# A change to a kernel

A Trainium2 kernel in raw Bass. Each change is traced through the code before it is run; then its result is given, and at the end why.

## The inputs

From the reference program:

~~~python
D_MODEL = 1024
BATCH = 1
SEQ = 256
DEPTH = 1
HEAD_DIM = 64
NSA_HEADS = 8
NSA_KV_GROUPS = 2
NSA_HPG = NSA_HEADS // NSA_KV_GROUPS
NSA_WIDTH = NSA_HEADS * HEAD_DIM
NSA_KV_COLS = NSA_KV_GROUPS * HEAD_DIM
FOX_HEADS = 8
FOX_WIDTH = FOX_HEADS * HEAD_DIM
CMP_BLOCK = 32
CMP_STRIDE = 16
CMP_HIDDEN = 256
SEL_BLOCK = 64
SEL_TOPN = 16
SEL_Q_BLOCK = 32
WINDOW = 512
Q_BLOCK = 128
N_EXPERTS = 32
TOP_K = 4
D_FF = D_MODEL
SWIGLU_LIMIT = 7.0
SWIGLU_ALPHA = 1.702
RMS_EPS = 1e-6
NEG_INF = -1e30
FORCED_SCORE = 1e9
S1 = NSA_WIDTH
S2 = S1 + 6 * NSA_KV_COLS
S3 = S2 + 3 * NSA_HEADS
S4 = S3 + 3 * FOX_WIDTH
S5 = S4 + FOX_HEADS
D_IN = S5 + 2 * D_MODEL
kernel_name = 'hybrid_nsa_fox_moe_block'
~~~

The reference program's inputs, by name, type and shape:

~~~text
x: float32 [1, 256, 1024]
g_attn: float32 [1, 1024]
w_in: float32 [1, 1024, 4896]
qn_nsa: float32 [1, 64]
kn_cmp: float32 [1, 64]
kn_sel: float32 [1, 64]
kn_win: float32 [1, 64]
pos_cmp_k: float32 [1, 32, 64]
w_ck1: float32 [1, 2048, 256]
b_ck1: float32 [1, 256]
w_ck2: float32 [1, 256, 64]
b_ck2: float32 [1, 64]
pos_cmp_v: float32 [1, 32, 64]
w_cv1: float32 [1, 2048, 256]
b_cv1: float32 [1, 256]
w_cv2: float32 [1, 256, 64]
b_cv2: float32 [1, 64]
b_nsa_gate: float32 [1, 24]
qn_fox: float32 [1, 64]
kn_fox: float32 [1, 64]
b_forget: float32 [1, 8]
w_up_nsa: float32 [1, 512, 1024]
w_up_fox: float32 [1, 512, 1024]
b_merge: float32 [1, 2048]
w_out: float32 [1, 1024, 1024]
g_mlp: float32 [1, 1024]
w_router: float32 [1, 1024, 32]
b_router: float32 [1, 32]
w_e_gate: float32 [1, 32, 1024, 1024]
b_e_gate: float32 [1, 32, 1024]
w_e_up: float32 [1, 32, 1024, 1024]
b_e_up: float32 [1, 32, 1024]
w_e_down: float32 [1, 32, 1024, 1024]
b_e_down: float32 [1, 32, 1024]
~~~

## The kernel

This version passes the check below. Parts that the changes do not touch are left out, as marked.

~~~python
from contextlib import ExitStack
import concourse.bass as bass
from concourse import mybir
ALU = mybir.AluOpType
ACT = mybir.ActivationFunctionType
F32 = mybir.dt.float32
F32R = mybir.dt.float32r
I32 = mybir.dt.int32
AX = mybir.AxisListType
P = 128
T = 256
NT = T // P
# ... lines 13 to 16 left out
HN = 8
G = 2
HF = 8
NC = 16
CMP_BLOCK, CMP_STRIDE = 32, 16
E = 32
C = 64
ROUNDS = T // C
# ... lines 25 to 28 left out
LIMIT, SWISH = 7.0, 1.702
RING = (3, 4, 5)
EX_ORDER = (7, 3, 6, 4, 5, 0, 1, 2)
EX_SLOTS = len(EX_ORDER)
IN_HEADS = EX_SLOTS
STEPS = 4
# ... lines 35 to 41 left out
def build(nc, a, out):
    with ExitStack() as ctx:
        def sb(name, shape, dt=F32):
            return ctx.enter_context(nc.sbuf_tensor(name, shape, dt))
        def sem(name):
            return ctx.enter_context(nc.semaphore(name))
        banks = [ctx.enter_context(nc.psum_tensor(f"bank{i}", [P, 512], F32)) for i in range(4)]
        bank45 = ctx.enter_context(nc.psum_tensor("bank45", [P, 2, 512], F32))
        bank67 = ctx.enter_context(nc.psum_tensor("bank67", [P, 2, 512], F32))
        PJ = [banks[0], banks[1]]
# ... lines 52 to 57 stand in the diff
        ring = sb("ring", [P, EX_SLOTS, 4096])
        spare = sb("spare", [P, 2, 4096])
        x = sb("x", [P, NT, D])
        with ExitStack() as parts:
            oT_hi = parts.enter_context(nc.sbuf_tensor("oT_hi", [P, 4, 2, T], F32R))
        xn = sb("xn", [P, NT, D])
        rows = ring[:, 7, :]
        with ExitStack() as parts:
            oT_lo = parts.enter_context(nc.sbuf_tensor("oT_lo", [P, 4, 2, T], F32R))
        with ExitStack() as parts:
            parts.enter_context(nc.sbuf_tensor("expert_rows", [P, 1536], F32))
            bias_parts = parts.enter_context(nc.sbuf_tensor("bias_parts", [P, 2, 512], F32R))
        OT_PLACE = (0, 3, 1, 2)
        heads = sb("heads", [P, 7200])
# ... lines 72 to 80 left out
        ident = sb("ident", [P, P])
        causal = sb("causal", [P, T])
        upto = sb("upto", [P, P])
        before = upto
# ... lines 85 to 94 left out
        total_i = sb("total_i", [1, 3], I32)
# ... lines 96 to 128 left out
        e_g, e_sig, e_u, e_h, e_y = (hb(2560 + 512 * i) for i in range(5))
        e_hT = hb(5120).rearrange("p (k h s) -> p k h s", h=2, s=C)
# ... lines 131 to 146 left out
        gate = sm_(48, "p (t n) -> p t n", t=NT)
# ... lines 148 to 176 left out
        hotT = work[:, 896:1152].rearrange("p (t q) -> p t q", t=NT)
        combT = work[0:E, 1152:1408].rearrange("p (t q) -> p t q", t=NT)
        logits = work[:, 1472:1536].rearrange("p (t e) -> p t e", t=NT)
        x_in = [sem(f"x_in{t}") for t in range(NT)]
        vec_in, small_in, ebias_in, bdown_in, out_sent = map(sem, (
            "vec_in", "small_in", "ebias_in", "bdown_in", "out_sent"))
        gain_rows_in, kv_lead_in, w_c2_in, w_r_in = map(sem, ("gain_rows_in", "kv_lead_in", "w_c2_in", "w_r_in"))
        gain_turned, gain_kept = sem("gain_turned"), sem("gain_kept")
        ring_in = [sem(f"ring_in{i}") for i in range(EX_SLOTS)] + [sem("in_heads")]
        spare_in = [sem(f"spare_in{i}") for i in range(2)]
        vrow_set, pool_step, consts_made = map(sem, ("vrow_set", "pool_step", "consts_made"))
        mean_made, inv_made = sem("mean_made"), sem("inv_made")
        order_made = sem("order_made")
        v_step, a_step, v_loop_step = sem("vector_step"), sem("scalar_step"), sem("vector_loop_step")
        vec_turned, vec_kept = sem("vec_turned"), sem("vec_kept")
        xn_made, xn_turned, hT_made = sem("xn_made"), sem("xn_turned"), sem("hT_made")
        hT_hi_made, hT_lo_made = sem("hT_hi_made"), sem("hT_lo_made")
        hi_made, chunk_used = sem("hi_made"), sem("chunk_used")
        lo_made, lo_made_v = sem("low_made_by_gpsimd"), sem("low_made_by_vector")
        proj_done, proj_read_a, proj_read_v = sem("proj_done"), sem("proj_read_a"), sem("proj_read_v")
        gates_kept, gates_tanh, f_abs, f_exp, f_ln, f_neg = map(sem, (
            "gates_kept", "gates_tanh", "f_abs", "f_exp", "f_ln", "f_neg"))
        f_summed, f_placed = sem("f_summed"), sem("f_placed")
        kv_turned, blk_made, hid_done, hid_in, hid_tanh, hid_made, hid_rows, hid_turned = map(sem, (
            "kv_turned", "blk_made", "hid_done", "hid_in", "hid_tanh", "hid_made", "hid_rows", "hid_turned"))
        ck_done, ck_kept, ck_turned, ck_ready = map(sem, ("ck_done", "ck_kept", "ck_turned", "ck_ready"))
        turned, kept_a, kept_v = sem("turned"), sem("kept_a"), sem("kept_v")
        cs_done, cs_max, cs_exp, cp_made, cp_turned, cpT_made = map(sem, (
            "cs_done", "cs_max", "cs_exp", "cp_made", "cp_turned", "cpT_made"))
        s_done, s_max, p_made, p_scaled, p_turned, pT_made, o_done = map(sem, (
            "s_done", "s_max", "p_made", "p_scaled", "p_turned", "pT_made", "o_done"))
        merge_done, merge_made = sem("merge_done"), sem("merge_made")
        oT_hi_made, oT_lo_made, up_done, y_made, yT_hi_made, yT_lo_made, out_used, out_done = map(sem, (
            "oT_hi_made", "oT_lo_made", "up_done", "y_made", "yT_hi_made", "yT_lo_made", "out_used",
            "out_done"))
        squared, xn_ready, summed, lg_moved, lg_exp, comb_made = map(sem, ("squared", "xn_ready", "summed", "lg_moved", "lg_exp", "comb_made"))
        lg_done, sel_made, pos_done, route_made, comb_turned, combT_made = map(sem, (
            "lg_done", "sel_made", "pos_done", "route_made", "comb_turned", "combT_made"))
        hot_made, gathered, ex_made = sem("hot_made"), sem("gathered"), sem("ex_made")
        bias_hi_made, bias_made, sel_ready, gain_in = map(sem, ("bias_hi_made", "bias_made", "sel_ready", "gain_in"))
        last_half, load_counted = sem("last_out_half"), sem("load_counted")
        hotw_made, hotw_turned, hotT_made = sem("hotw_made"), sem("hotw_turned"), sem("hotT_made")
        half_done = {m: sem(f"expert_{m}_half_done") for m in ("gate", "up", "down")}
        mat_done = {m: sem(f"expert_{m}_done") for m in ("gate", "up", "down")}
        g_made, sig_made, up_read, eh_made, eh_turned, ehT_made = map(sem, (
# ... lines 222 to 227 stand in the diff
            + [([k[:, t] for t in range(NT)], kT, gain_of(row)) for k, kT, row in ((ks_tok, ksT, R_KS), (kw_tok, kwT, R_KW))]
        N_WIDE = len(WIDE)
        UNITS = [(fk_tok, fkT, 2 * i, gain_of(R_KF)) for i in range(4)] \
            + [(fq_tok, fqT, 2 * i, scaled[:, 20:21]) for i in range(4)]
        N_UNITS = N_WIDE + len(UNITS)
# ... lines 233 to 260 left out
        view, arrives, n_in = {}, {}, [0] * (EX_SLOTS + 1)
        for name, pieces, k, n in BLOCKS:
            s = slot_of[name]
            place = heads if s == IN_HEADS else ring[:, s, :]
# ... lines 265 to 311 left out
        def wait_block(eng, name):
            s, v = arrives[name]
            eng.wait_ge(ring_in[s], v)
        BODY = [("gate", 0, 0), ("down", 0, 1), ("down", 1, 1), ("gate", 1, 0), ("up", 0, 0), ("up", 1, 0)]
        HEAD = [("gate", 0), ("gate", 1), ("up", 0), ("up", 1)]
        def ex_place(m, h, u, first=False):
            if first:
# ... lines 319 to 324 stand in the diff
            return ap.unsqueeze(2).to_broadcast([ap.shape[0], ap.shape[1], n])
        @block.sync
        def _(sp):
            for t in range(NT):
                sp.dma_start(x[:, t, :], a["x"][0, P * t:P * t + P, :]).then_inc(x_in[t], 16)
            def load(name, pieces):
                for u, (src, c0, w) in enumerate(pieces):
                    part = slice(DH * u, DH * u + DH) if name == "up_nsa" else slice(0, P)
                    sp.dma_start(view[name][part, :, c0:c0 + w], src).then_inc(ring_in[slot_of[name]], 16)
# ... lines 334 to 336 left out
            sp.dma_start(view["kv"][:, 4:8, :], w_in[:, 4:8, C_KV:C_KV + 512]).then_inc(ring_in[slot_of["kv"]], 16)
# ... lines 338 to 356 left out
            def source(m, h, e):
                src = a[ex_src[m]][0, bass.ds(e, 1)] if not isinstance(e, int) else a[ex_src[m]][0, e:e + 1]
                return src.rearrange("o (h p k) n -> h p (o k n)", h=2, p=P)[h]
            def load_half(m, h, e, place):
                s = EX_ORDER[place % EX_SLOTS]
# ... lines 362 to 368 stand in the diff
                    for user in ex_freed[ex_place(m, h, 0, True)]:
                        sp.wait_ge(*user)
                    load_half(m, h, 0, ex_place(m, h, 0, True))
            def expert_body(base, u, last=False):
                it = base + u
                if isinstance(it, int):
                    e, e_before, now, prev = it, it - 1, it, it - 1
                else:
                    e = sp.snap(sp.to_reg(it & (E - 1)), min_val=0, max_val=E - 1)
                    e_before = sp.snap(sp.to_reg((it - 1) & (E - 1)), min_val=0, max_val=E - 1)
                    now, prev = sp.to_reg(it), sp.to_reg(it - 1)
                freed_by = [(half_done["up"], prev), (mat_done["up"], prev), (half_done["gate"], now),
                            (half_done["down"], prev), (mat_done["down"], prev), (mat_done["gate"], now)]
                for i, (m, h, back) in enumerate(BODY):
                    if last and m == "gate":
                        continue
                    place = ex_place(m, h, u - back)
                    first = isinstance(it, int) and it == 1
                    if first and place < EX_SLOTS:
                        for user in ex_freed[place]:
                            sp.wait_ge(*user)
                    elif first and (m, h) == ("up", 0):
                        sp.wait_ge(half_done["gate"], 1)
                    else:
                        sp.wait_ge(*freed_by[i])
                    load_half(m, h, e_before if back else e, place)
# ... lines 395 to 413 left out
            for u in range(1, STEPS):
                expert_body(0, u)
            with sp.Fori(STEPS, E - STEPS, STEPS) as base:
                for u in range(STEPS):
                    expert_body(base, u)
            sp.wait_ge(route_made, 1)
            total = sp.value_load(total_i[0:1, 0:1], min_val=E, max_val=ROUNDS * E)
            last_step = sp.value_load(total_i[0:1, 1:2], min_val=E - 1, max_val=ROUNDS * E - 1)
            more = sp.value_load(total_i[0:1, 2:3], min_val=0, max_val=ROUNDS * E - E)
            last_base = sp.snap(sp.to_reg(more + (E - STEPS)), min_val=E - STEPS, max_val=ROUNDS * E - STEPS)
            with sp.If(total > E):
                with sp.Fori(E - STEPS, last_base, STEPS) as base:
# ... lines 426 to 443 stand in the diff
            def step(ins):
                n[0] += 1
                ins.then_inc(pool_step, 1)
                pool.wait_ge(pool_step, n[0])
            nc.gpsimd.memset(vrow, 1.0).then_inc(vrow_set, 1)
            step(nc.gpsimd.memset(minus_half, -0.5))
            step(nc.gpsimd.memset(ident[:, :], 0.0))
            nc.gpsimd.affine_select(out=ident[:, :], in_=ident[:, :], compare_op=ALU.not_equal, fill=1.0,
                                    base=0, pattern=[[-1, P]], channel_multiplier=1).then_inc(consts_made, 1)
            step(nc.gpsimd.memset(ones[:, :], 1.0))
            nc.gpsimd.affine_select(out=upto[:, :], in_=ones[:, :], compare_op=ALU.is_ge, fill=0.0,
                                    base=0, pattern=[[1, P]], channel_multiplier=-1)
            step(nc.gpsimd.iota(causal[:, :], pattern=[[1, T]], base=0, channel_multiplier=0,
                                allow_small_or_imprecise_dtypes=True))
            nc.gpsimd.affine_select(out=causal[:, :], in_=causal[:, :], compare_op=ALU.is_ge, fill=NEG,
                                    base=P, pattern=[[-1, T]], channel_multiplier=1)
# ... lines 460 to 468 left out
            step(nc.gpsimd.affine_select(out=cmask[:, :, :], in_=cmask[:, :, :], compare_op=ALU.is_ge, fill=0.0,
                                         base=1 - CMP_BLOCK, pattern=[[P, NT], [-CMP_STRIDE, NC]], channel_multiplier=1))
            step(nc.gpsimd.iota(cneg[:, :, :], pattern=[[0, NT], [CMP_STRIDE, NC]], base=CMP_BLOCK - 1, channel_multiplier=0,
                                allow_small_or_imprecise_dtypes=True))
            nc.gpsimd.affine_select(out=cneg[:, :, :], in_=cneg[:, :, :], compare_op=ALU.is_ge, fill=NEG,
                                    base=1 - CMP_BLOCK, pattern=[[P, NT], [-CMP_STRIDE, NC]], channel_multiplier=1)
# ... lines 475 to 488 left out
            step(nc.gpsimd.affine_select(out=own_head[:, :], in_=own_head[:, :], compare_op=ALU.is_ge, fill=0.0,
                                         base=0, pattern=[[-NC, HN]], channel_multiplier=1))
            nc.gpsimd.affine_select(out=own_head[:, :], in_=own_head[:, :], compare_op=ALU.is_ge, fill=0.0,
                                    base=NC - 1, pattern=[[NC, HN]], channel_multiplier=-1)
# ... lines 493 to 509 left out
        def _(act):
            n = [0]
            def step(ins):
                n[0] += 1
                ins.then_inc(a_step, 1)
                act.wait_ge(a_step, n[0])
# ... lines 516 to 527 left out
            def keep_high_tile(t, j):
                act.wait_ge(hT_made, 2 * t + j + 1)
                k, q = slice(4 * j, 4 * j + 4), slice(P * t, P * t + P)
                nc.scalar.activation(hT_hi[:, k, q], hT[:, k, q], ACT.Copy).then_inc(hT_hi_made, 1)
            def keep_high_lead(k):
                act.wait_ge(kv_lead_in, 16)
                nc.scalar.activation(w_hi[:, k, :], view["kv"][:, k, :], ACT.Copy).then_inc(hi_made, 1)
# ... lines 535 to 548 left out
            for i in range(12):
# ... lines 550 to 569 left out
                elif b == 1:
                    nc.scalar.activation(vw[:, t], ps[:, 128:256].rearrange("p (g d) -> p g d", g=G), ACT.Copy)
                    nc.scalar.activation(gates[:, t], ps[:, 256:288], ACT.Copy).then_inc(gates_kept, 1)
                    nc.scalar.activation(sq[i % 2][:, 0:P], ps[:, 0:128], ACT.Square).then_inc(proj_read_a, 1)
                    if t == 1:
                        act.wait_ge(gates_kept, 2)
                        nc.scalar.activation(gate[:, :, :], gates[:, :, 0:24], ACT.Tanh, scale=0.5).then_inc(gates_tanh, 1)
# ... lines 577 to 581 left out
                elif b == 5:
                    nc.scalar.activation(fv[:, t], ps[:, :].rearrange("p (h d) -> p h d", h=HF), ACT.Copy).then_inc(proj_read_a, 1)
# ... lines 584 to 588 left out
            def keep_unit_a(n):
                act.wait_ge(turned, n + 1)
                if n < N_WIDE:
                    _, dst, gain = WIDE[n]
                    ins = nc.scalar.activation(dst, TB[0][:, 0:T], ACT.Copy, scale=gain)
                else:
                    _, dst, h0, gain = UNITS[n - N_WIDE]
# ... lines 596 to 615 left out
            def keep_high_o(mix):
                act.wait_ge(o_done, mix + 1)
                for j in range(2):
                    nc.scalar.activation(oT_hi[:, OT_PLACE[2 * mix + j]], OB[j].rearrange("p (k t) -> p k t", k=2),
                                         ACT.Copy).then_inc(oT_hi_made, 1)
# ... lines 621 to 634 left out
            for c in range(KD):
# ... lines 636 to 639 left out
                nc.scalar.activation(yT_hi[:, c, :], yT[:, c, :], ACT.Copy).then_inc(yT_hi_made, 1)
            for kk in range(3, KD):
# ... lines 642 to 646 left out
                if kk == 5:
                    act.wait_ge(ebias_in, 16 * 8)
                    nc.scalar.activation(bias_hi, e_bias[:, :, :], ACT.Copy).then_inc(bias_hi_made, 1)
# ... lines 650 to 660 left out
            def keep_hot(done):
                act.wait_ge(hotw_turned, done)
                nc.scalar.activation(hotT, bank45[:, 1, 0:T].rearrange("p (t q) -> p t q", t=NT), ACT.Copy).then_inc(hotT_made, 1)
            def keep_y(done):
                act.wait_ge(mat_done["down"], done)
                nc.scalar.activation(e_y, banks[3][:, :], ACT.Copy).then_inc(y_kept, 1)
            def expert(it, first):
                if not first:
                    keep_hot(it)
                    keep_y(it)
                act.wait_ge(g_made, it + 1)
                nc.scalar.activation(e_sig, e_g, ACT.Sigmoid, scale=SWISH).then_inc(sig_made, 1)
            expert(0, True)
            act.wait_ge(route_made, 1)
            total = act.value_load(total_i[0:1, 0:1], min_val=E, max_val=ROUNDS * E)
            for u in range(1, STEPS):
                expert(u, False)
            with act.Fori(STEPS, total, STEPS) as base:
# ... lines 679 to 685 stand in the diff
            def step(ins):
                n[0] += 1
                ins.then_inc(v_step, 1)
                dve.wait_ge(v_step, n[0])
            n_inv = [0]
            def inv_rms(dst, src, width):
                nc.vector.tensor_scalar(dst, src, 1.0 / width, EPS, ALU.mult, ALU.add).then_inc(mean_made, 1)
# ... lines 693 to 697 left out
            def keep_hT_tile(gain_col, bank_list, base, t):
                for j in range(2):
                    dve.wait_ge(xn_turned, base + 2 * t + j + 1)
# ... lines 701 to 707 left out
            nc.vector.tensor_copy(vcol[:, R_GA:R_GA + KD], TB[0][:, 0:KD]).then_inc(gain_kept, 1)
# ... lines 709 to 728 left out
            def head_mean(i, n_heads):
# ... lines 730 to 732 left out
                nc.vector.tensor_scalar(rrq[:, 0:n_heads], ssq[:, 0:n_heads], 1.0 / DH, EPS, ALU.mult, ALU.add).then_inc(mean_made, 1)
# ... lines 734 to 750 left out
            def make_blocks(v):
                dve.wait_ge(kv_turned, v + 1)
                tb = TB[v].rearrange("p (g t) -> p g t", g=G)
                for par in range(2):
                    lo = 64 * par
                    for half in range(2):
# ... lines 757 to 760 left out
                        dst = blk[v][lo:lo + 64, 8 * half:8 * half + 8, :, 0:NC - 1].rearrange("p m g i -> p g i m")
# ... lines 762 to 810 left out
            nc.vector.scalar_tensor_tensor(out=hflat, in0=hid_b, scalar=1.0, in1=hid_a, op0=ALU.add, op1=ALU.mult).then_inc(hid_made, 1)
            head_scale(7, 0, HF, fk_tok[:, 1, :, 0:DH])
            dve.wait_ge(f_summed, 1)
            nc.vector.tensor_tensor(before[:, :], upto[:, :], ident[:, :], ALU.subtract).then_inc(order_made, 1)
            nc.vector.tensor_copy(b_router, OB[0][:, 32:64])
            nc.vector.tensor_copy(fk_tok[:, :, :, DH], OB[0][:, 0:16].rearrange("p (t h) -> p t h", t=NT)).then_inc(f_placed, 1)
# ... lines 817 to 824 left out
            nc.vector.tensor_scalar(ck_r[0:NC, :], ck_ss[0:NC, :], 1.0 / DH, EPS, ALU.mult, ALU.add).then_inc(mean_made, 1)
# ... lines 826 to 841 left out
            def keep_unit(n):
                dve.wait_ge(turned, n + 1)
                if n < N_WIDE:
                    _, dst, gain = WIDE[n]
                    ins = nc.vector.tensor_scalar(dst, TB[1][:, 0:T], gain, None, ALU.mult)
                else:
                    _, dst, h0, gain = UNITS[n - N_WIDE]
# ... lines 849 to 882 left out
            def row_max(i, u):
# ... lines 884 to 890 left out
                nc.vector.tensor_tensor_reduce(sm[u][:, P:384], S[u][:, P:384], mask[:, :], scale, -NEG * 2,
                                               ALU.add, ALU.min, nmx[:, u, 1:2]).then_inc(s_max, 1)
            def keep_pT(m):
                dve.wait_ge(p_turned, m + 1)
                nc.vector.tensor_copy(prT[m % 2], TB[m % 2][:, 0:384]).then_inc(pT_made, 1)
# ... lines 896 to 933 left out
            for c in range(KD):
# ... lines 935 to 940 left out
                nc.vector.tensor_tensor(yT[:, c, :], yT[:, c, :], tmp_up, ALU.add).then_inc(y_made, 1)
# ... lines 942 to 956 left out
            for m in range(2):
                nc.vector.scalar_tensor_tensor(out=bias_parts[:, m, :], in0=bias_hi[:, m, :], scalar=less_hi[:, 0:1],
                                               in1=e_bias[:, m, :], op0=ALU.mult, op1=ALU.add).then_inc(bias_made, 1)
# ... lines 960 to 964 left out
            def mean_of(t):
                nc.vector.tensor_scalar(rr[:, t:t + 1], ss[:, t:t + 1], 1.0 / D, EPS, ALU.mult, ALU.add).then_inc(mean_made, 1)
# ... lines 967 to 999 left out
            nc.vector.tensor_tensor(chosen, above[:, :, :], count, ALU.add).then_inc(sel_made, 1)
# ... lines 1001 to 1010 left out
            for t in range(NT):
                nc.vector.scalar_tensor_tensor(out=hot[:, t, :, :], in0=slot_no[:, :].unsqueeze(1).to_broadcast([P, 2, C]), scalar=1.0,
                                               in1=above[:, t, 0:2].unsqueeze(2).to_broadcast([P, 2, C]),
                                               op0=ALU.add, op1=ALU.is_equal).then_inc(hot_made, 1)
# ... lines 1015 to 1017 left out
            for t in range(NT):
                last = nc.vector.tensor_tensor(rt[:, :, :, t], above[:, t, :].unsqueeze(1).to_broadcast([P, ROUNDS, E]),
                                               col(round_off[:, :], E), ALU.add)
            for t in range(NT):
                last = nc.vector.tensor_copy(rt[:, :, :, 2 + t], comb[:, t, :].unsqueeze(1).to_broadcast([P, ROUNDS, E]))
            step(last)
            dve.wait_ge(load_counted, 1)
            step(nc.vector.tensor_reduce(tot[:, 0:1], S[1][:, 0:E], AX.X, ALU.max))
            step(nc.vector.tensor_scalar(tot[:, 1:2], tot[:, 0:1], float(C), None, ALU.is_gt))
            for r in range(2, ROUNDS):
                step(nc.vector.scalar_tensor_tensor(out=tot[:, 1:2], in0=tot[:, 0:1], scalar=float(C * r), in1=tot[:, 1:2],
                                                    op0=ALU.is_gt, op1=ALU.add))
            step(nc.vector.tensor_scalar(tot[:, 2:3], tot[:, 1:2], float(E), float(E), ALU.mult, ALU.add))
# ... lines 1031 to 1037 stand in the diff
                    ins.then_inc(v_loop_step, 1)
                    dve.wait_ge(v_loop_step, it * CHAIN + k[0])
                rv = route[:, :].rearrange("p (s j) -> p s j", j=4)
                rcols = rv[:, it:it + 4, :] if isinstance(it, int) else rv[:, bass.ds(it, 4), :]
# ... lines 1042 to 1048 stand in the diff
                            j = 4 * (2 + i) + t
                            last = nc.vector.tensor_scalar(hot[:, t, i, :], slot_no[:, :], now[:, j:j + 1], None, ALU.is_equal)
                        last.then_inc(hot_made, 1)
                if not first:
                    dve.wait_ge(hotw_turned, it)
                for t in range(NT):
# ... lines 1055 to 1067 stand in the diff
                chain(nc.vector.scalar_tensor_tensor(out=e_u, in0=e_u, scalar=1.0, in1=e_g, op0=ALU.add, op1=ALU.mult))
                dve.wait_ge(sig_made, it + 1)
                nc.vector.tensor_tensor(e_h.rearrange("q (k p) -> q p k", k=4), e_u.rearrange("q (p k) -> q p k", k=4),
                                        e_sig.rearrange("q (p k) -> q p k", k=4), ALU.mult).then_inc(eh_made, 1)
                assert k[0] == CHAIN
            def keep_hT(done):
                dve.wait_ge(eh_turned, done)
                nc.vector.tensor_copy(e_hT, bank45[:, 0, :].rearrange("p (k h s) -> p k h s", h=2, s=C)).then_inc(ehT_made, 1)
            def next_sel(it, u):
                e1 = (it + 1) & (E - 1)
                sel = sel_cols[:, :, e1:e1 + 1] if isinstance(e1, int) else sel_cols[:, :, bass.ds(e1, 1)]
                dve.wait_ge(half_done["up"], it)
                nc.vector.tensor_copy(e_sel[:, (u + 1) % 2, :].rearrange("p (h s) -> p h s", h=2),
                                      sel.to_broadcast([P, 2, C])).then_inc(sel_ready, 1)
            def keep_x(i, u):
                if u % 2 == 0:
                    dst, c = ex_tail, 4
                else:
                    dst, c = ex_lead[((u + 1) // 2) % 2], 0
                dve.wait_ge(gathered, i + 2)
                nc.vector.tensor_tensor(dst, banks[0][:, :].rearrange("p (k s) -> p k s", s=2 * C),
                                        col(gain_m[:, c:c + 4], 2 * C), ALU.mult).then_inc(ex_made, 1)
            def add_rows(i):
                for j in range(4):
                    t, h = j // 2, j % 2
                    dve.wait_ge(spread_done, i * 4 + j + 1)
                    ins = nc.vector.tensor_tensor(x[:, t, 512 * h:512 * h + 512], x[:, t, 512 * h:512 * h + 512],
                                                  bank67[:, j % 2, :], ALU.add)
                    ins.then_inc(added if t == 0 else rows_added, 1)
            dve.wait_ge(gain_in, 16)
            keep_x(-1, -1)
            dve.wait_ge(comb_turned, 1)
            nc.vector.tensor_copy(combT, bank45[0:E, 1, T:2 * T].rearrange("p (t q) -> p t q", t=NT)).then_inc(combT_made, 1)
            expert(0, 0, True)
            dve.wait_ge(route_made, 1)
# ... lines 1103 to 1113 stand in the diff
            def turn_rows(src, t, bank_list):
                for j in range(2):
                    for k in range(4):
                        c = P * (4 * j + k)
                        last = nc.tensor.transpose(bank_list[2 * t + j][:, P * k:P * k + P], src[:, t, c:c + P], ident[:, :])
                    last.then_inc(xn_turned, 1)
            pe.wait_ge(consts_made, 1)
            for _ in range(10):
                mm(OB[0][:, 0:P], ident[:, :], ident[:, :], start=True, stop=True)
            pe.wait_ge(gain_rows_in, 16)
            nc.tensor.transpose(TB[0][:, 0:KD], vrow[0:KD, :], ident[0:KD, 0:KD]).then_inc(gain_turned, 1)
# ... lines 1125 to 1160 left out
            nc.tensor.transpose(TB[0][:, 0:R_ALL], vrow[:, :], ident[0:R_ALL, 0:R_ALL]).then_inc(vec_turned, 1)
# ... lines 1162 to 1186 left out
            nc.tensor.transpose(S[0][:, P:2 * P], hid_a, ident[:, :]).then_inc(hid_turned, 1)
# ... lines 1188 to 1192 left out
            mm(OB[0][:, 8:16], upto[:, :], fb[:, 1, :], start=False, stop=True).then_inc(f_summed, 1)
# ... lines 1194 to 1210 left out
            def turn_heads(n):
# ... lines 1212 to 1216 left out
                else:
                    src, dst, h0, gain = UNITS[n - N_WIDE]
# ... lines 1219 to 1397 left out
            def keep_warm(n, bank=S[0]):
                for _ in range(n):
                    mm(bank[:, 0:P], ident[:, :], ones[:, :], start=True, stop=True)
# ... lines 1401 to 1403 left out
            mm(TB[1][:, 0:E], before[:, :], chosen[:, 0, :], start=True, stop=True)
            mm(TB[1][:, E:2 * E], ones[:, :], chosen[:, 0, :], start=True, stop=False)
            mm(TB[1][:, E:2 * E], before[:, :], chosen[:, 1, :], start=False, stop=True).then_inc(pos_done, 1)
            mm(S[1][:, 0:E], ones[:, :], chosen[:, 0, :], start=True, stop=False)
            mm(S[1][:, 0:E], ones[:, :], chosen[:, 1, :], start=False, stop=True).then_inc(load_counted, 1)
            def gather(n, half, newest):
                if newest:
                    pe.wait_ge(hot_made, n)
                for k in range(4):
                    c = P * (4 * half + k)
                    for t in range(NT):
# ... lines 1415 to 1428 stand in the diff
                    mm(bank[:, :], e_sel[:, u % 2, :], bias_parts[:, (m == "up") * 1, :], start=True, stop=False)
                for k in range(4):
                    kk = 4 * h + k
                    for half in range(2):
                        last = mm(bank[C * half:C * half + C, :], lhs(kk), w[:, k, 512 * half:512 * half + 512],
                                  start=(kk == 0 and m == "down"), stop=(kk == KD - 1))
                last.then_inc((half_done, mat_done)[h][m], 1)
            def scatter(i, t, biases=False):
                if biases and t == 0:
                    pe.wait_ge(combT_made, 1)
                    pe.wait_ge(bdown_in, 16)
                if t == 0:
                    pe.wait_ge(y_kept, i + 1)
                    pe.wait_ge(hotT_made, i + 1)
                    if not (isinstance(i, int) and i == 0):
                        pe.wait_ge(rows_added, i * 2)
                for h in range(2):
                    if t == 1:
                        pe.wait_ge(added, i * 2 + h + 1)
                    if biases:
                        mm(bank67[:, h, :], combT[:, t, :], b_down[:, 512 * h:512 * h + 512], start=True, stop=False)
                    mm(bank67[:, h, :], hotT[C * h:C * h + C, t, :], e_y[C * h:C * h + C, :], start=not biases, stop=True).then_inc(spread_done, 1)
            def x_of(u):
                c = C * (u % 2)
                return lambda kk: (ex_lead[(u // 2) % 2][:, kk, c:c + C] if kk < 4 else ex_tail[:, kk - 4, c:c + C])
            def h_of(kk):
                return e_hT[:, kk % 4, kk // 4, :]
            def turn_hot(done):
                pe.wait_ge(hotw_made, done)
                for t in range(NT):
                    last = nc.tensor.transpose(bank45[:, 1, P * t:P * t + P], hotw[:, t, :, :].rearrange("p u s -> p (u s)"), ident[:, :])
                last.then_inc(hotw_turned, 1)
            def turn_h(done):
                pe.wait_ge(eh_made, done)
# ... lines 1463 to 1495 stand in the diff
            pe.wait_ge(comb_made, 1)
            for t in range(NT):
                last = nc.tensor.transpose(bank45[0:E, 1, T + P * t:T + P * t + P], comb[:, t, :], ident[:, :])
            last.then_inc(comb_turned, 1)
            pe.wait_ge(bias_made, 2)
            keep_warm(2)
            expert(0, 0, True)
            pe.wait_ge(route_made, 1)
            total = pe.value_load(total_i[0:1, 0:1], min_val=E, max_val=ROUNDS * E)
            last_step = pe.value_load(total_i[0:1, 1:2], min_val=E - 1, max_val=ROUNDS * E - 1)
            for u in range(1, STEPS):
                expert(0, u)
            more = pe.value_load(total_i[0:1, 2:3], min_val=0, max_val=ROUNDS * E - E)
            last_base = pe.snap(pe.to_reg(more + (E - STEPS)), min_val=E - STEPS, max_val=ROUNDS * E - STEPS)
            with pe.Fori(STEPS, last_base, STEPS) as base:
# ... lines 1511 to 1526 stand in the diff
        'w_e_down', 'b_e_down']
def kernel(**inputs):
    import numpy as _np
    import concourse.bacc as _bacc
    from concourse import mybir as _mybir
# ... lines 1532 to 1542 left out
~~~

## The check

Each version is built for the chip and then run in the instruction-level simulator with its race detector on. The run must end, and the outputs must be finite and agree with the reference within bounds. A version can fail by a data race, a semaphore race, a deadlock, NaN or inf, wrong values, a read of memory that it has not written, or a refusal by the build. The simulator fills memory that was never written with NaN and refuses most reads of bytes that still belong to an earlier tile.

## Change 1, to the kernel above

~~~diff
--- before.py
+++ after.py
@@ -52,6 +52,7 @@
         S = [banks[2], banks[3]]
         TB = [bank45[:, 0, :], bank45[:, 1, :]]
         OB = [bank67[:, 0, :], bank67[:, 1, :]]
+        LAST_BANKS = [OB, [banks[1], banks[2]]]
         with ExitStack() as parts:
             w_hi, w_lo = (parts.enter_context(nc.sbuf_tensor(n, [P, KD, 512], F32R)) for n in ("w_hi", "w_lo"))
             hT_hi, hT_lo = (parts.enter_context(nc.sbuf_tensor(n, [P, KD, T], F32R)) for n in ("hT_hi", "hT_lo"))
@@ -222,6 +223,7 @@
             "g_made", "sig_made", "up_read", "eh_made", "eh_turned", "ehT_made"))
         y_kept, spread_done, added, rows_added = map(sem, (
             "y_kept", "spread_done", "added", "rows_added"))
+        last_down, last_spread, last_added = sem("last_down_half"), sem("last_spread"), sem("last_added")
         def gain_of(r):
             return vcol[:, r:r + 1]
         WIDE = [([q_tok[:, t, i] for t in range(NT)], qT[:, i, :], scaled[:, 16 + i:17 + i]) for i in range(4)] \
@@ -319,6 +321,9 @@
                 return HEAD.index((m, h))
             i = [(bm, bh) for bm, bh, _ in BODY].index((m, h))
             return len(BODY) * (u + BODY[i][2]) - 2 + i
+        LEFT_OUT = [ex_place("gate", h, 0) for h in range(2)]
+        def left_out(place):
+            return sum(place > left and (place - left) % EX_SLOTS == 0 for left in LEFT_OUT)
         fills = len(BODY) * STEPS // EX_SLOTS
         ex_src = {"gate": "w_e_gate", "up": "w_e_up", "down": "w_e_down"}
         def col(ap, n):
@@ -362,7 +367,7 @@
                 sp.dma_start(ring[:, s, :], source(m, h, e)).then_inc(ring_in[s], 16)
             def load_spares():
                 for h in range(2):
-                    sp.dma_start(spare[:, h, :], source("gate", h, E - 1)).then_inc(spare_in[h], 16)
+                    sp.dma_start(spare[:, h, :], source("gate", h, E - STEPS)).then_inc(spare_in[h], 16)
             def expert_head(first, end):
                 for m, h in HEAD[first:end]:
                     sp.wait_ge(vrow_set, 1)
@@ -426,18 +431,18 @@
                     for u in range(STEPS):
                         expert_body(base, u)
             for u in range(STEPS):
-                expert_body(last_base, u, u == STEPS - 1)
+                expert_body(last_base, u, u == 0)
             sp.wait_ge(mat_done["up"], last_step)
             load_half("down", 0, E - 1, ex_place("down", 0, STEPS - 1))
             sp.wait_ge(half_done["gate"], total)
             load_half("down", 1, E - 1, ex_place("down", 1, STEPS - 1))
-            for t in range(NT):
-                if t == 0:
-                    sp.wait_ge(added, total + total)
-                else:
-                    sp.wait_ge(rows_added, total + total)
-                sp.dma_start(out[0, P * t:P * t + P, :], x[:, t, :]).then_inc(out_sent, 16)
-            sp.wait_ge(out_sent, 32)
+            xo = x[:, :, :].rearrange("p t (h c n) -> p t h c n", h=2, c=2)
+            for c in range(2):
+                for t in range(NT):
+                    sp.wait_ge(last_added, 2 * NT * c + 2 * t + 2)
+                    dst = out[0, P * t:P * t + P, :].rearrange("p (h c n) -> p h c n", h=2, c=2)
+                    sp.dma_start(dst[:, :, c, :], xo[:, t, :, c, :]).then_inc(out_sent, 16)
+            sp.wait_ge(out_sent, 64)
         @block.gpsimd
         def _(pool):
             n = [0]
@@ -679,7 +684,9 @@
                 for u in range(STEPS):
                     expert(base + u, False)
             keep_hot(total)
-            keep_y(total)
+            for c in range(2):
+                act.wait_ge(last_down, c + 1)
+                nc.scalar.activation(e_y[:, 256 * c:256 * c + 256], banks[3][:, 256 * c:256 * c + 256], ACT.Copy).then_inc(y_kept, 1)
         @block.vector
         def _(dve):
             n = [0]
@@ -1031,7 +1038,7 @@
             nc.vector.tensor_scalar(tot[:, 3:4], tot[:, 2:3], -1.0, None, ALU.add)
             step(nc.vector.tensor_scalar(tot[:, 4:5], tot[:, 2:3], -float(E), None, ALU.add))
             nc.vector.tensor_copy(total_i[:, :], tot[0:1, 2:5]).then_inc(route_made, 1)
-            def expert(it, u, first):
+            def expert(it, u, first, last=False):
                 k = [0]
                 def chain(ins):
                     k[0] += 1
@@ -1042,7 +1049,8 @@
                 chain(nc.vector.tensor_copy(now.rearrange("p (s j) -> p s j", j=4), rcols))
                 if not first:
                     keep_hT(it)
-                keep_x(it, u)
+                if not last:
+                    keep_x(it, u)
                 if u % 2 == 0:
                     for t in range(NT):
                         for i in range(2):
@@ -1055,13 +1063,23 @@
                     last = nc.vector.tensor_scalar(hotw[:, t, :, :], slot_no[:, :].unsqueeze(1).to_broadcast([P, 2, C]),
                                                    now[:, t:t + 1], now[:, 2 + t:3 + t], ALU.is_equal, ALU.mult)
                 last.then_inc(hotw_made, 1)
-                if not first:
+                if not first and not last:
                     next_sel(it, u)
                 dve.wait_ge(mat_done["gate"], it + 1)
                 nc.vector.tensor_scalar(e_g, banks[1][:, :], LIMIT, None, ALU.min).then_inc(g_made, 1)
                 if not first:
                     add_rows(it - 1)
                 dve.wait_ge(mat_done["up"], it + 1)
+                if last:
+                    dve.wait_ge(sig_made, it + 1)
+                    for i in range(2):
+                        rows_u, rows_g, rows_s, up = (w.rearrange("q (p k) -> q p k", k=4)[:, :, 2 * i:2 * i + 2]
+                                                      for w in (e_u, e_g, e_sig, banks[2][:, :]))
+                        step(nc.vector.tensor_scalar(rows_u, up, LIMIT, -LIMIT, ALU.min, ALU.max))
+                        step(nc.vector.scalar_tensor_tensor(out=rows_u, in0=rows_u, scalar=1.0, in1=rows_g, op0=ALU.add, op1=ALU.mult))
+                        nc.vector.tensor_tensor(e_h.rearrange("q (k p) -> q p k", k=4)[:, :, 2 * i:2 * i + 2], rows_u, rows_s,
+                                                ALU.mult).then_inc(eh_made, 1)
+                    return
                 nc.vector.tensor_scalar(e_u, banks[2][:, :], LIMIT, -LIMIT, ALU.min, ALU.max).then_inc(up_read, 1)
                 dve.wait_ge(up_read, it + 1)
                 dve.wait_ge(g_made, it + 1)
@@ -1103,11 +1121,24 @@
             total = dve.value_load(total_i[0:1, 0:1], min_val=E, max_val=ROUNDS * E)
             for u in range(1, STEPS):
                 expert(u, u, False)
-            with dve.Fori(STEPS, total, STEPS) as base:
+            more = dve.value_load(total_i[0:1, 2:3], min_val=0, max_val=ROUNDS * E - E)
+            last_base = dve.snap(dve.to_reg(more + (E - STEPS)), min_val=E - STEPS, max_val=ROUNDS * E - STEPS)
+            with dve.Fori(STEPS, last_base, STEPS) as base:
                 for u in range(STEPS):
                     expert(base + u, u, False)
-            keep_hT(total)
-            add_rows(dve.value_load(total_i[0:1, 1:2], min_val=E - 1, max_val=ROUNDS * E - 1))
+            for u in range(STEPS):
+                expert(last_base + u, u, False, u == STEPS - 1)
+            for i in range(2):
+                dve.wait_ge(eh_turned, total + i)
+                nc.vector.tensor_copy(e_hT[:, 2 * i:2 * i + 2], bank45[:, 0, 256 * i:256 * i + 256].rearrange(
+                    "p (k h s) -> p k h s", h=2, s=C)).then_inc(ehT_made, 1)
+            for c in range(2):
+                for t in range(NT):
+                    for h in range(2):
+                        dve.wait_ge(last_spread, 2 * NT * c + 2 * t + h + 1)
+                        o = 512 * h + 256 * c
+                        nc.vector.tensor_tensor(x[:, t, o:o + 256], x[:, t, o:o + 256], LAST_BANKS[t][h][:, 256 * c:256 * c + 256],
+                                                ALU.add).then_inc(last_added, 1)
         @block.tensor
         def _(pe):
             mm = nc.tensor.matmul
@@ -1415,14 +1446,14 @@
                         last = mm(banks[0][:, P * k:P * k + P], xn[:, t, c:c + P], hot[:, t, :, :].rearrange("p u s -> p (u s)"),
                                   start=(t == 0), stop=(t == NT - 1))
                 last.then_inc(gathered, 1)
-            def product(m, h, bank, lhs, it, base, u, first=False, kept=False, left_out=0):
-                if kept:
+            def product(m, h, bank, lhs, it, base, u, first=False, in_last=False):
+                place = ex_place(m, h, u, first)
+                if in_last and place in LEFT_OUT:
                     pe.wait_ge(spare_in[h], 16)
                     w = spare[:, h, :].rearrange("p (k n) -> p k n", k=4)
                 else:
-                    place = ex_place(m, h, u, first)
-                    s, nth = EX_ORDER[place % EX_SLOTS], place // EX_SLOTS + 1
-                    pe.wait_ge(ring_in[s], n_in[s] + 16 * (nth - left_out) + base * (16 * fills // STEPS))
+                    s, nth = EX_ORDER[place % EX_SLOTS], place // EX_SLOTS + 1 - (left_out(place) if in_last else 0)
+                    pe.wait_ge(ring_in[s], n_in[s] + 16 * nth + base * (16 * fills // STEPS))
                     w = ring[:, s, :].rearrange("p (k n) -> p k n", k=4)
                 if h == 0 and m != "down":
                     pe.wait_ge(sel_ready, it + 1)
@@ -1463,33 +1494,33 @@
                 for k in range(4):
                     last = nc.tensor.transpose(bank45[:, 0, P * k:P * k + P], e_h[:, P * k:P * k + P], ident[:, :])
                 last.then_inc(eh_turned, 1)
-            def expert(base, u, first=False, last=False):
+            def expert(base, u, first=False, in_last=False):
                 it = base + u
                 if u % 2 == 0:
                     pe.wait_ge(ex_made, it + 1)
                 if not first:
                     pe.wait_ge(g_made, it)
-                product("gate", 0, banks[1], x_of(u), it, base, u, first, last)
+                product("gate", 0, banks[1], x_of(u), it, base, u, first, in_last)
                 if not first:
                     turn_h(it)
                 if u % 2 == 0:
                     gather(None, 1, False)
-                else:
+                elif not (in_last and u == STEPS - 1):
                     gather(it + 3, 0, True)
                 if not first:
                     turn_hot(it)
                     pe.wait_ge(ehT_made, it)
-                    product("down", 0, banks[3], h_of, it - 1, base, u - 1)
-                    product("down", 1, banks[3], h_of, it - 1, base, u - 1)
+                    product("down", 0, banks[3], h_of, it - 1, base, u - 1, False, in_last)
+                    product("down", 1, banks[3], h_of, it - 1, base, u - 1, False, in_last)
                 if u % 2 == 0:
                     pe.wait_ge(ex_made, it + 2)
-                product("gate", 1, banks[1], x_of(u), it, base, u, first, last)
+                product("gate", 1, banks[1], x_of(u), it, base, u, first, in_last)
                 if not first:
                     scatter(it - 1, 0, isinstance(it, int) and it == 3)
-                product("up", 0, banks[2], x_of(u), it, base, u, first)
+                product("up", 0, banks[2], x_of(u), it, base, u, first, in_last)
                 if not first:
                     scatter(it - 1, 1, isinstance(it, int) and it == 3)
-                product("up", 1, banks[2], x_of(u), it, base, u, first)
+                product("up", 1, banks[2], x_of(u), it, base, u, first, in_last)
             pe.wait_ge(xn_ready, 1)
             keep_warm(3)
             gather(2, 0, True)
@@ -1511,16 +1542,44 @@
                 for u in range(STEPS):
                     expert(base, u)
             for u in range(STEPS):
-                expert(last_base, u, False, u == STEPS - 1)
+                expert(last_base, u, False, True)
             pe.wait_ge(g_made, total)
-            keep_warm(10, banks[1])
-            turn_h(total)
-            turn_hot(total)
-            pe.wait_ge(ehT_made, total)
-            product("down", 0, banks[3], h_of, None, total, -1)
-            product("down", 1, banks[3], h_of, None, total, -1, left_out=1)
-            scatter(last_step, 0)
-            scatter(last_step, 1)
+            keep_warm(6, banks[1])
+            for i in range(2):
+                pe.wait_ge(eh_made, total + i)
+                for k in range(2 * i, 2 * i + 2):
+                    last = nc.tensor.transpose(bank45[:, 0, P * k:P * k + P], e_h[:, P * k:P * k + P], ident[:, :])
+                last.then_inc(eh_turned, 1)
+                if i == 0:
+                    turn_hot(total)
+            w_last = []
+            for h in range(2):
+                place = ex_place("down", h, STEPS - 1)
+                s, nth = EX_ORDER[place % EX_SLOTS], place // EX_SLOTS + 1 - left_out(place)
+                w_last.append((s, n_in[s] + 16 * nth + last_base * (16 * fills // STEPS)))
+            for c in range(2):
+                for i in range(2):
+                    if c == 0:
+                        pe.wait_ge(ehT_made, total + i)
+                    for h in range(2):
+                        s, v = w_last[h]
+                        if c == 0 and i == 0:
+                            pe.wait_ge(ring_in[s], v)
+                        w = ring[:, s, :].rearrange("p (k n) -> p k n", k=4)
+                        for k in range(2 * i, 2 * i + 2):
+                            for half in range(2):
+                                o = 512 * half + 256 * c
+                                last = mm(banks[3][C * half:C * half + C, 256 * c:256 * c + 256], h_of(4 * h + k), w[:, k, o:o + 256],
+                                          start=(i == 0 and h == 0 and k == 0), stop=(i == 1 and h == 1 and k == 3))
+                last.then_inc(last_down, 1)
+            pe.wait_ge(hotT_made, total)
+            pe.wait_ge(rows_added, last_step + last_step)
+            for c in range(2):
+                pe.wait_ge(y_kept, total + c)
+                for t in range(NT):
+                    for h in range(2):
+                        mm(LAST_BANKS[t][h][:, 256 * c:256 * c + 256], hotT[C * h:C * h + C, t, :], e_y[C * h:C * h + C, 256 * c:256 * c + 256],
+                           start=True, stop=True).then_inc(last_spread, 1)
 _INS = ['x', 'g_attn', 'w_in', 'qn_nsa', 'kn_cmp', 'kn_sel', 'kn_win', 'pos_cmp_k', 'w_ck1', 'b_ck1', 'w_ck2', 'b_ck2',
         'pos_cmp_v', 'w_cv1', 'b_cv1', 'w_cv2', 'b_cv2', 'b_nsa_gate', 'qn_fox', 'kn_fox', 'b_forget', 'w_up_nsa',
         'w_up_fox', 'b_merge', 'w_out', 'g_mlp', 'w_router', 'b_router', 'w_e_gate', 'b_e_gate', 'w_e_up', 'b_e_up',
~~~

### Trace

1. The hunks in order.
- `LAST_BANKS` names OB (bank67), banks[1] and banks[2].
- Three semaphores are added: `last_down`, `last_spread`, `last_added`.
- `LEFT_OUT` and `left_out(place)` are added for ring counts.
- The spares now load the gate weights of expert E-STEPS = 28.
- SP: the last four bodies skip gate loads at u == 0. The output leaves in four DMAs.
- ACT: e_y is copied in two column halves behind `last_down`.
- DVE: `expert` gets a parameter `last=False`. It guards `keep_x` and `next_sel` and selects a split tail. The final four experts are peeled.
- PE: `product` takes `in_last`, one gather is skipped, and the tail is written out in halves.

2. Ring places. `ex_place("gate", 0, 0)` = -2 and `ex_place("gate", 1, 0)` = 6*0 - 2 + 3 = 1, so LEFT_OUT = [-2, 1]. Does a later count drift? `fills` = 24 // 8 = 3, so the base term is 12 per expert. Place 6 shares its slot with -2: 6 // 8 + 1 - 1 = 0, hence n_in + 12*base. The fill before it is place 14 of the preceding base: n_in + 12*(base - 4) + 32 = n_in + 12*base - 16. One more load gives the awaited value. Place 9 gives 2 - 1 = 1, likewise one load more than place -7.

3. Last down loads. Place 23 gives nth 3, and 48 + 12*last_base equals the old 12*total. Place 24 gives nth 4, and 64 + 12*last_base = 16 + 12*total. Neither shares a slot with -2 or 1. Place 16 is loaded again now, and `sp.wait_ge(half_done["gate"], total)` frees it before place 24. The counts agree.

4. Spare contents. `last_base` is more + 28 with more a multiple of 32, so `it & 31` is 28 at u = 0. That is the expert in the spare.

5. PE and DVE hand-offs in the tail, taking the DVE code as the parameter name suggests. `gathered` must reach last_step + 1 for `keep_x(last_step - 1)`: one initial gather plus one per expert 0..last_step-1 gives exactly that. `eh_made`, `eh_turned` and `ehT_made` would stand at total - 1 and take two increments each, matching `total + i`. `y_kept` does the same for `total + c`. The intended numbers balance.

6. Output. `last_added` runs over c, t, h. SP waits for 2, 4, 6, 8, and each DMA reads the 256-column pieces those adds wrote. `out_sent` reaches 64.

7. Same-bank accesses. ACT reads banks[3] columns 0:256 after `last_down` 1 while PE may be writing columns 256:512. The Trainium skill's PSUM page says different engines on one bank and quadrant collide even at disjoint columns. Likewise DVE reads of bank45[:, 0, 0:256] can meet the second pair of transposes, and the adds can meet the c = 1 matmuls. This is a real hazard if the tail is reached; the printed lines do not order them.

8. The DVE function as Python executes it. The header is `def expert(it, u, first, last=False):`. Is `last` still the parameter when it is tested the second time? The first test, `if not last: keep_x(it, u)`, precedes any assignment at u = 0. Then comes `last = nc.vector.tensor_scalar(hot[:, t, i, :], ...)` for even u, and for every u:
`last = nc.vector.tensor_scalar(hotw[:, t, :, :], ...)`
`last.then_inc(hotw_made, 1)`.
The name is rebound to an instruction object. Nothing restores it.

9. Consequences at build time. `if not first and not last: next_sel(it, u)` sees an object, which is truthy as an ordinary Python object. So `next_sel` is never traced. `if last:` is likewise taken in all calls, including `expert(0, 0, True)`, and ends in `return`. The ordinary path with `up_read`, the second `chain` and `assert k[0] == CHAIN` is never reached, so the assertion cannot expose this.

10. CHAIN. The ordinary body has two chain calls: the copy into `now`, and `chain(nc.vector.scalar_tensor_tensor(out=e_u, ...))`. The definition of CHAIN is left out, but the passing version's `assert k[0] == CHAIN` fixes it at 2 from those calls, the ranges between being printed.

11. Run DVE by hand. Expert 0: the copy into `now` raises `v_loop_step` to 1, and the wait is 0*2 + 1 = 1, which passes. The rest takes the tail branch, with no second chain call. `sig_made` 1 arrives, since ACT's `expert(0, True)` needs only `g_made` 1. `eh_made` goes to 2. Expert 1: the copy raises `v_loop_step` to 2, then `dve.wait_ge(v_loop_step, it * CHAIN + k[0])` asks for 1*2 + 1 = 3. Only DVE increments it, and DVE is stopped at this wait. It never passes.

12. What the others do. PE in expert 1 passes `turn_h(1)` on `eh_made` >= 1 and `turn_hot(1)` on `hotw_made` 1, then waits at `pe.wait_ge(ehT_made, it)` for 1. `keep_hT(1)` stands after DVE's stuck wait. "ACT has no `mat_done[\"down\"]` 1, and SP runs out of freed slots." Everything stops.

13. Does another fault come earlier? In expert 0 `eh_made` reaches 1 when only columns 0:256 of e_h are written, while `turn_h(1)` reads all 512 columns after waiting for 1. The second half's write is ordered by nothing at that wait. In time, PE first runs the whole gate product of expert 1, so the second write probably lands; a strict happens-before detector could still report a data race here. This is the rival finding.

14. Even without the chain wait, the missing `next_sel` would starve `pe.wait_ge(sel_ready, it + 1)` a little later; the initial count of `sel_ready` lies in lines left out, but it is finite.

15. Weighing. The ring counts, spare and tail semaphores hold up as intended, but the rebound name `last` turns every DVE expert into the last one. The hang at expert 1 needs no timing: 2 increments against a wait for 3. The e_h race depends on how the detector orders the wait, and the bank overlap of step 7 is never reached. A deadlock is forecast, with a data race the less likely first report.

Verdict before the run: it deadlocks (chance of passing: 2 in 100).

### Result

The version failed with a data race.

~~~text
RaceCondition: Single-core race (core 0)
WRITE(heads) without proper synchronization with prior op READ(heads) which is PE instruction #1429, but this WRITE is only synchronized with PE instructions through #1417.
Prior Instruction I-4466 :  PE Matmult out=[dt.float32@bank45_set+256:[[1024, 128], [1, 128]]] in=[dt.float32@ident_set:[[128, 128], [1, 128]], dt.float32@heads_set+4352:[[7200, 128], [1, 128]]] start_tensor_calc=True stop_tensor_calc=True is_transpose=True tile_size=(128, 128) tile_position=(0, 0) 
Current Instruction I-2089 : DVE TensorTensor wait:S[vector_step]>=82 out=[dt.float32@heads_set+4352:[[7200, 128], [1, 128], [128, 2]]] in=[dt.float32@heads_set+3586:[[7200, 128], [4, 128], [1, 2]], dt.float32@heads_set+3074:[[7200, 128], [4, 128], [1, 2]]] op=AluOpType.mult  update:S[eh_made]++1
~~~

## Trying a fix

Steps 8, 9 and 13 found it. In DVE `expert(0, 0, True)`, the write at `heads` 4352, `vector_step` 82, is the second `e_h` half; PE #1429 is the `turn_h(1)` transpose released by the first half's `eh_made`. The parameter needs a name that no instruction rebinds.

~~~diff
--- before.py
+++ after.py
@@ -1039,5 +1039,5 @@
             step(nc.vector.tensor_scalar(tot[:, 4:5], tot[:, 2:3], -float(E), None, ALU.add))
             nc.vector.tensor_copy(total_i[:, :], tot[0:1, 2:5]).then_inc(route_made, 1)
-            def expert(it, u, first, last=False):
+            def expert(it, u, first, final=False):
                 k = [0]
                 def chain(ins):
@@ -1050,5 +1050,5 @@
                 if not first:
                     keep_hT(it)
-                if not last:
+                if not final:
                     keep_x(it, u)
                 if u % 2 == 0:
@@ -1064,5 +1064,5 @@
                                                    now[:, t:t + 1], now[:, 2 + t:3 + t], ALU.is_equal, ALU.mult)
                 last.then_inc(hotw_made, 1)
-                if not first and not last:
+                if not first and not final:
                     next_sel(it, u)
                 dve.wait_ge(mat_done["gate"], it + 1)
@@ -1071,5 +1071,5 @@
                     add_rows(it - 1)
                 dve.wait_ge(mat_done["up"], it + 1)
-                if last:
+                if final:
                     dve.wait_ge(sig_made, it + 1)
                     for i in range(2):
~~~

Only the peeled expert with `u == STEPS - 1` now takes the split tail; the others issue `next_sel`, both chain calls and one `eh_made`. The tail counts then start at `total - 1` and match every wait. What was hidden can now show: disjoint-column overlaps of two engines in banks[3], bank45 and `LAST_BANKS`, which a byte-based detector would accept, and extra DVE registers for `last_base`. A pass is the likelier outcome. Chance of passing: 83 in 100.

The patched version failed with a data race.

~~~text
PsumBankConflict: PSUM bank conflict (core 0): PE WRITE(bank45) and the earlier DVE READ(bank45) both use PSUM bank 4, partitions 0-31, and nothing orders them: the earlier instruction is DVE instruction #929 and engine PE is only synchronized with DVE instructions through #928. Two engines may not access one 2048-byte PSUM bank within the same 32-partition quadrant at the same time, reads included and whether or not their bytes overlap (here partitions 0-127 on DVE and 0-127 on PE): the bank is one single-ported RAM per partition and the hardware does not arbitrate. On trn2 the NEFF runs to completion and NRT reports TRAINIUM_NC_ERROR_TYPE_PSUM_COLLISION (NRT_EXEC_COMPLETED_WITH_ERR, code 1004), a colliding read can return corrupted data and a colliding Activation or DVE write is mostly dropped; measured for every pairing of a PE write, an Activation read or write and a DVE read or write in one block, clean across quadrants and across banks. Order the two with a semaphore wait, or put them on different banks. (neuron-cc's scheduler fences such pairs, in a pass concourse does not run
~~~

### A second try, on top of the first

The first fault is gone; the run shows another that it hid, the hazard of step 7. DVE #929 is likely the first-pair copy from bank45 in the tail: PE waits `eh_made` `total + 1`, reached by the product before it, #928, then writes the second pair into bank 4. Nothing orders PE behind that copy. The change's split by columns causes it, and twice more: ACT reads banks[3] while PE forms its other half, and the adds read `LAST_BANKS` while `c` = 1 is written. A repair must separate banks or wait. The second pair goes to banks[0], free after `ex_made` reached `total`; the second down half to `TB[0]`, free after `ehT_made`. The spread pieces keep their four banks, so each `c` = 1 write waits for the `last_added` of the same bank.

~~~diff
--- before.py
+++ after.py
@@ -54,4 +54,6 @@
         OB = [bank67[:, 0, :], bank67[:, 1, :]]
         LAST_BANKS = [OB, [banks[1], banks[2]]]
+        LAST_TURN = [TB[0], banks[0]]
+        LAST_DOWN = [banks[3], TB[0]]
         with ExitStack() as parts:
             w_hi, w_lo = (parts.enter_context(nc.sbuf_tensor(n, [P, KD, 512], F32R)) for n in ("w_hi", "w_lo"))
@@ -687,5 +689,5 @@
             for c in range(2):
                 act.wait_ge(last_down, c + 1)
-                nc.scalar.activation(e_y[:, 256 * c:256 * c + 256], banks[3][:, 256 * c:256 * c + 256], ACT.Copy).then_inc(y_kept, 1)
+                nc.scalar.activation(e_y[:, 256 * c:256 * c + 256], LAST_DOWN[c][:, 256 * c:256 * c + 256], ACT.Copy).then_inc(y_kept, 1)
         @block.vector
         def _(dve):
@@ -1131,5 +1133,5 @@
             for i in range(2):
                 dve.wait_ge(eh_turned, total + i)
-                nc.vector.tensor_copy(e_hT[:, 2 * i:2 * i + 2], bank45[:, 0, 256 * i:256 * i + 256].rearrange(
+                nc.vector.tensor_copy(e_hT[:, 2 * i:2 * i + 2], LAST_TURN[i][:, 256 * i:256 * i + 256].rearrange(
                     "p (k h s) -> p k h s", h=2, s=C)).then_inc(ehT_made, 1)
             for c in range(2):
@@ -1549,5 +1551,5 @@
                 pe.wait_ge(eh_made, total + i)
                 for k in range(2 * i, 2 * i + 2):
-                    last = nc.tensor.transpose(bank45[:, 0, P * k:P * k + P], e_h[:, P * k:P * k + P], ident[:, :])
+                    last = nc.tensor.transpose(LAST_TURN[i][:, P * k:P * k + P], e_h[:, P * k:P * k + P], ident[:, :])
                 last.then_inc(eh_turned, 1)
                 if i == 0:
@@ -1570,5 +1572,5 @@
                             for half in range(2):
                                 o = 512 * half + 256 * c
-                                last = mm(banks[3][C * half:C * half + C, 256 * c:256 * c + 256], h_of(4 * h + k), w[:, k, o:o + 256],
+                                last = mm(LAST_DOWN[c][C * half:C * half + C, 256 * c:256 * c + 256], h_of(4 * h + k), w[:, k, o:o + 256],
                                           start=(i == 0 and h == 0 and k == 0), stop=(i == 1 and h == 1 and k == 3))
                 last.then_inc(last_down, 1)
@@ -1579,4 +1581,6 @@
                 for t in range(NT):
                     for h in range(2):
+                        if c == 1:
+                            pe.wait_ge(last_added, 2 * t + h + 1)
                         mm(LAST_BANKS[t][h][:, 256 * c:256 * c + 256], hotT[C * h:C * h + C, t, :], e_y[C * h:C * h + C, 256 * c:256 * c + 256],
                            start=True, stop=True).then_inc(last_spread, 1)
~~~

Each half of the transposes and of the down product now has its own bank, and every reuse follows a wait on its last reader. The adds of `c` = 0 depend only on spreads of `c` = 0, so the new `last_added` waits for 1 to 4 cannot close a cycle. banks[1] and banks[2] are free after `g_made` `total` and `eh_made` `total + 1`. The remaining risk is an untested part behind this tail or an access in left-out lines. Chance of passing: 85 in 100.

The patched version passed the check.

The run confirms that the renamed parameter and the tail with separate banks pass the check together; no chip ran the patched version. The patch cures both faults. It gives up only the overlap of a `c` = 1 spread write with the `c` = 0 add in the same bank. No run tested the later hunks singly. The first forecast's "the others issue `next_sel`" is false for `expert(0, 0, True)`, where `not first` fails.

## Why change 1 failed

Two rules decide the case. The first comes from the code: a semaphore increment covers only the work before it. Before the change, one `eh_made` increment followed the write of all of `e_h`, so `turn_h` could read the whole block.

The second is stated by the Trainium skill's PSUM page and by the second message: two engines may not use one bank and quadrant at the same time, even at disjoint columns. Before the change, whole-bank hand-offs kept it: PE waited `ehT_made` after `keep_hT`, ACT copied banks[3] only after `mat_done["down"]`, and `scatter` waited for `added` and `rows_added` before it wrote bank67 again. The split tail kept the data order of each half but lost the order between the halves.

A chip can be harmed by both: stale activations can be transposed in the first, and a colliding read can return wrong data in the second. By the code, DVE would also hang in expert 1 of the failing version; the run stopped before that point.

The trace in hindsight. Steps 8 and 9 found the rebound name, and step 13 found the reported pair. The error is in the weighing. "the second write probably lands" assumed that PE reaches `turn_h(1)` late, but the message records the read as prior. Step 13 also has PE run "the whole gate product of expert 1" first, while only `product("gate", 0, ...)` stands before `turn_h(1)`. The guess was beside the point: no wait orders the pair under either timing, as step 13 itself said. For the same reason step 15 is wrong that "The e_h race depends on how the detector orders the wait": the second write is ordered neither before nor after the transposes that read it.

The race lies between DVE expert 0's second half and `turn_h(1)`. The hang of step 11 needs DVE to leave expert 0 and issue expert 1's copy first. Its arithmetic (2 against 1*2 + 1 = 3) stands but was not run.

Step 7 named a separate real fault. Once the first was mended, the check reported a bank45 case. That DVE #929 is the first-pair copy in the tail is inferred from the order of the code, since the message prints only its number. The patched version gives banks[3] and the adds an order or a bank of their own as well; those two overlaps follow from the code and no run reported them. The ring counts of steps 2 and 3 recount correctly.

To carry over. When a flag parameter is added to a builder function, look for a local assignment to the same name before each test. If one fault yields both an unordered access and a later stuck wait, forecast whichever the engines meet first in program order. When a PSUM hand-off is split by columns, check the order of the engines by bank and quadrant, since a repair can bring a hidden bank conflict into reach.
